# A change to a kernel

A Trainium2 kernel in raw Bass. Each change is traced through the code before it is run; then its result is given, and at the end why.

## The inputs

From the reference program:

~~~python
D_MODEL = 1024
BATCH = 1
SEQ = 256
DEPTH = 1
MIX_WIDTH = D_MODEL
CONV_CH = MIX_WIDTH // 2
RWKV_CH = MIX_WIDTH - CONV_CH
RWKV_HEAD = 64
RWKV_HEADS = RWKV_CH // RWKV_HEAD
CONV_WIDTH = 31
LORA_W = 64
LORA_A = 64
LORA_G = 128
RWKV_PROJ = 3 * RWKV_CH + LORA_W + LORA_A + LORA_G
IN_PROJ = 2 * CONV_CH + RWKV_PROJ
RWKV_SPLITS = [RWKV_CH, 2 * RWKV_CH, 3 * RWKV_CH, 3 * RWKV_CH + LORA_W, 3 * RWKV_CH + LORA_W + LORA_A]
PEER_HEADS = 8
PEER_NKEYS = 128
PEER_EXPERTS = PEER_NKEYS * PEER_NKEYS
PEER_DQ = 256
PEER_TOPK = 16
PEER_CHUNK = 128
RMS_EPS = 1e-6
LN_EPS = 1e-5
GN_EPS = 64e-5
F32 = jnp.float32
HEAD_DIM = 128
DSA_HEADS = 4
MOBA_HEADS = 4
IDX_HEADS = 8
IDX_DIM = 64
DSA_TOPK_MAX = 256
MOBA_BLOCK = 256
MOBA_TOPK = 3
D_FF = -(-8 * D_MODEL // 768) * 256
ROPE_THETA = 10000.0
EPS = 1e-6
NEG = -1e30
DSA_Q_BLOCK = 128
MOBA_Q_BLOCK = 32
DSA_W = DSA_HEADS * HEAD_DIM
MOBA_W = MOBA_HEADS * HEAD_DIM
IN_W = sum(IN_SIZES)
N_MOD = 6
def setup_inputs(seed=0):
    out = dict(first_inputs(seed))
    for name, value in second_inputs(seed + 1).items():
        if name != "x":
            out[name + "_2"] = value
    return out
def setup_inputs(seed=0):
    import zlib
    import numpy as np
    out = dict(_drawn_inputs(seed))
    spreads = {}
    factors = {'norm_mix_g': 4.509,
     'conv_dw_b': 5.268,
     'conv_ln_w': 6.759,
     'conv_ln_b': 6.914,
     'rwkv_w2': 2.905,
     'rwkv_a0': 4.147,
     'rwkv_k_k': 3.416,
     'rwkv_k_a': 3.591,
     'rwkv_gn_w': 7.424,
     'rwkv_gn_b': 7.369,
     'norm_ffn_g': 8.0,
     'g_mix_norm_2': 5.077,
     'g_ffn_norm_2': 4.07,
     'g_q_dsa_2': 8.0,
     'g_k_dsa_2': 8.0,
     'g_q_moba_2': 8.0,
     'g_k_moba_2': 8.0}
    for name, (base, spread) in spreads.items():
        noise = np.random.default_rng([zlib.crc32(name.encode()), seed]).standard_normal(out[name].shape)
        drawn = base * np.exp(spread * noise) if base else spread * noise
        out[name] = __import__('jax').numpy.asarray(drawn.astype(out[name].dtype))
    for name, factor in factors.items():
        out[name] = (out[name] * factor).astype(out[name].dtype)
    return out
~~~

## The kernel

This version passes the check below. Parts that the changes do not touch are left out, as marked.

~~~python
from contextlib import ExitStack
import numpy as np
import concourse.bass as bass
from concourse import mybir
ALU = mybir.AluOpType
ACT = mybir.ActivationFunctionType
F32 = mybir.dt.float32
U32 = mybir.dt.uint32
F32R = mybir.dt.float32r
AX_X = mybir.AxisListType.X
P = 128
D = 1024
KT = D // P
# ... lines 14 to 19 left out
C = 64
NC = T // C
# ... lines 22 to 30 left out
RING = 4
SLOT = KT * 512
# ... lines 33 to 50 left out
SLOTS = {}
# ... lines 52 to 96 left out
def build(nc, xT_in, vecs_in, consts_in, slots_in, experts_in, out):
    with ExitStack() as ctx:
        def sb(name, shape, dt=F32):
            return ctx.enter_context(nc.sbuf_tensor(name, shape, dt))
        def sem(name):
            return ctx.enter_context(nc.semaphore(name))
        psum = [ctx.enter_context(nc.psum_tensor(f"bank{i}", [P, 512], F32)) for i in range(8)]
        ring_at = -(-nc.sbuf_base // 32) * 32
        ring = sb("ring", [P, RING, SLOT])
        xT = sb("xT", [P, KT, T])
        uT = sb("uT", [P, KT, T])
        mixT = sb("mixT", [P, KT, T])
# ... lines 109 to 112 left out
        gain = sb("gain", [P, 4, KT])
        csil = sb("csil", [P, 2, KT, 32])
# ... lines 115 to 119 left out
        ring_r = nc.alloc_sbuf_tensor_at("ring_r", [P, RING, SLOT], F32R, offset=ring_at)
# ... lines 121 to 137 left out
        slot_loaded = [sem(f"slot_loaded{i}") for i in range(RING)]
        slot_used = [sem(f"slot_used{i}") for i in range(RING)]
        def slot(n, width=512, kts=KT, rounded=False):
            return (ring_r if rounded else ring)[:, n % RING, 0:kts * width].rearrange("p (k n) -> p k n", k=kts)
        def wait_slot(eng, n):
            eng.wait_ge(slot_loaded[n % RING], 16 * (n // RING + 1))
        def free_slot(ins, n):
            ins.then_inc(slot_used[n % RING], 1)
        def load_slots(eng, first, last):
            for n in range(first, min(last, NSLOTS)):
                if n >= RING:
                    eng.wait_ge(slot_used[n % RING], n // RING)
                eng.dma_start(ring[:, n % RING, :], slots_in[n]).then_inc(slot_loaded[n % RING], 16)
        def after(name, part=None):
            o, w = SLOTS[name]
            return o + (w if part is None else part) + RING
        def done(eng, ins, s, value):
            ins.then_inc(s, 1)
            eng.wait_ge(s, value)
        class Chain:
            def __init__(self, eng, s):
                self.eng, self.s, self.n = eng, s, 0
            def __call__(self, ins):
                self.n += 1
                done(self.eng, ins, self.s, self.n)
        seq_v, seq_a, seq_g = sem("seq_v"), sem("seq_a"), sem("seq_g")
        chains = {}
        def chain(key, eng, s):
            if key not in chains:
                chains[key] = Chain(eng, s)
            chains[key].eng = eng
            return chains[key]
        GV = [(0, SLOTS[n][0] + i) for n in ("ada", "ada2", "ada3") for i in range(SLOTS[n][1])]
        GV += [(1, SLOTS["mod2"][0] + i) for i in range(12)]
# ... lines 172 to 189 stand in the diff
            pe.wait_ge(gv_out, q + 1)
            for m in range(4):
                col = 4 * q + m
                ins = pe.matmul(psum[7][:, col:col + 1], mrow[:, m * P:(m + 1) * P], ones[:, 0:1],
                                start=True, stop=True)
            ins.then_inc(gv_col, 1)
        def act_mod_row(act, q):
            act.wait_ge(gv_row, q + 1)
# ... lines 198 to 204 stand in the diff
                if q > first:
                    pe_mod_cols(pe, q - 1)
            pe_mod_cols(pe, last - 1)
        c_ready, c_zero, in_ready = sem("c_ready"), sem("c_zero"), sem("in_ready")
        with nc.Block() as block:
            @block.sync
            def _(sp):
                sp.dma_start(vec[:], vecs_in).then_inc(in_ready, 16)
                load_slots(sp, 0, 2)
                sp.dma_start(con[:], consts_in).then_inc(in_ready, 16)
                sp.dma_start(xT[:], xT_in).then_inc(in_ready, 16)
                load_slots(sp, 2, after("ada"))
            @block.scalar
            def _(act):
                act.wait_ge(in_ready, 48)
                act.wait_ge(c_zero, 1)
                act.activation(csil[:, 0, :, 0], vcol("c", 0, 8), ACT.Silu).then_inc(c_ready, 1)
                act.activation(csil[:, 1, :, 0], vcol("c_2", 0, 8), ACT.Silu).then_inc(c_ready, 1)
                for q in range(4):
                    act_mod_row(act, q)
            @block.tensor
            def _(pe):
                pe.wait_ge(c_ready, 2)
                pe_mod(pe, 0, 4)
            @block.vector
            def _(dve):
                v = chain("v", dve, seq_v)
                dve.memset(csil[:], 0.0).then_inc(c_zero, 1)
                for j, e in enumerate((RMS_EPS, LN_EPS, GN_EPS, 1.0)):
                    v(dve.memset(epsc[:, j:j + 1], e))
                dve.wait_ge(in_ready, 48)
                dve.wait_ge(gv_col, 4)
                v(dve.tensor_tensor(mod1[:, 0:16], psum[7][:, 0:16], vcol("ada_b", 0, 16), ALU.add))
                v(dve.scalar_tensor_tensor(gain[:, 0, :], mod1[:, 8:16], 1.0, vcol("norm_mix_g", 0, 8), ALU.add, ALU.mult))
        if STOP == "mod":
            return
        nm_sq, nm_ms, nm_rstd, nm_n, nm_shift = (sem("nm_" + x) for x in ("sq", "ms", "rstd", "n", "shift"))
        shifted = [0]
        norms = [0]
        def inverse_root(act, dst, src, scale, eps, s, value):
            act.activation(dst, src, ACT.Ln, bias=eps, scale=scale).then_inc(s, 1)
            act.wait_ge(s, value)
            return act.activation(dst, dst, ACT.Exp, scale=-0.5)
        def act_squares(act, ready):
            for k in range(KT):
                ready(k)
                act.activation(uT[:, k, :], xT[:, k, :], ACT.Square).then_inc(nm_sq, 1)
        def pe_sum_squares(pe):
            for k in range(KT):
                pe.wait_ge(nm_sq, KT * norms[0] + k + 1)
                ins = pe.matmul(psum[0][:, 0:T], ones, uT[:, k, :], start=(k == 0), stop=(k == KT - 1))
            ins.then_inc(nm_ms, 1)
        class Norm:
# ... lines 258 to 260 left out
            def act(self, act, split):
# ... lines 262 to 265 left out
                for k in range(KT + 2):
                    if k < KT:
                        act.wait_ge(nm_n, KT * self.n + k + 1)
# ... lines 269 to 271 left out
                    if k >= 2 and k % 2:
                        act.wait_ge(nm_shift, shifted[0] - min(k, KT - 1) + k - 2)
# ... lines 274 to 276 left out
            def dve(self, dve, split):
                dve.wait_ge(nm_rstd, 2 * self.n + 2)
                for k in range(KT):
# ... lines 280 to 299 left out
        split_hi, split_lo, split_xhi, split_xlo = (sem("split_" + x) for x in ("hi", "lo", "xhi", "xlo"))
        class Split:
# ... lines 302 to 315 left out
            def weights(self, i, rounded=False):
                n, width, col, _ = self.pieces[i]
                return slot(n, width, self.kts, rounded)[:, :, col:col + P]
            def act_x_pair(self, act, k):
                act.copy(self.xh[:, k:k + 2], self.x[:, k:k + 2]).then_inc(split_xhi, 1)
# ... lines 321 to 328 left out
            def act_hi(self, act, i):
                if i < len(self.pieces):
# ... lines 331 to 333 left out
                    act.copy(self.hi[:, i % self.buffers], self.weights(i)).then_inc(split_hi, 1)
# ... lines 335 to 361 left out
        in_mm, in_ev, in_zero, in_glu = sem("in_mm"), sem("in_ev"), sem("in_zero"), sem("in_glu")
# ... lines 363 to 365 left out
        cv_acc, cv_sq, cv_mm, cv_sd, cv_out = (sem(f"cv_{x}") for x in ("acc", "sq", "mm", "sd", "out"))
        SPLIT = 8
        win = Split([(SLOTS["w_in"][0] + s, 512, col, i) for i, (s, col) in enumerate(w_in_tiles[:SPLIT])],
                    KT, uT, 10496, in_mm)
        with nc.Block() as block:
# ... lines 371 to 378 left out
            def _(pe):
                for i, (s, col) in enumerate(w_in_tiles):
# ... lines 381 to 385 left out
                    else:
# ... lines 387 to 389 left out
                        for k in range(KT):
                            ins = pe.matmul(dst, slot(n)[:, k, col:col + P], uT[:, k, :], start=(k == 0), stop=(k == KT - 1))
# ... lines 392 to 394 left out
                for ct in range(CT):
                    ins = pe.matmul(psum[0][:, 0:T], ones, mixT[:, ct, :], start=(ct == 0), stop=(ct == CT - 1))
# ... lines 397 to 403 left out
            def _(act):
                s0 = SLOTS["w_in"][0]
                mix_norm.act(act, win)
                for i in range(22):
# ... lines 408 to 410 left out
                    if i % 4 == 3 or i == 21:
                        act.sem_inc(slot_used[(s0 + i // 4) % RING], 1)
                    if i < 4:
                        ins = act.copy(ypad[:, i, TAPS - 1:], src)
                    elif i < 8:
                        ins = act.activation(mixT[:, i - 4, :], src, ACT.Sigmoid)
                    else:
                        ins = act.copy(pB[:, i - 8, 1:], src)
                    ins.then_inc(in_ev, 1)
                act.wait_ge(cv_acc, TAPS * CT + CT)
                act.activation(sqc, mixT[:, 0:CT, :], ACT.Square).then_inc(cv_sq, 1)
# ... lines 422 to 424 left out
                act.activation(mixT[:, 0:CT, :], mixT[:, 0:CT, :], ACT.Silu).then_inc(seq_a, 1)
                for q in (4, 5):
                    act_mod_row(act, q)
            @block.vector
            def _(dve):
# ... lines 430 to 434 left out
                for i in range(CT):
                    dve.wait_ge(in_ev, 5 + i)
                    dve.tensor_tensor(ypad[:, i, TAPS - 1:], ypad[:, i, TAPS - 1:], mixT[:, i, :], ALU.mult).then_inc(in_glu, 1)
                for j in range(TAPS):
                    for ct in range(CT):
                        n = j * CT + ct
                        src, wc = ypad[:, ct, j:j + T], vcol("conv_dw_w", n)
                        if j == 0:
                            dve.wait_ge(in_glu, ct + 1)
                            ins = dve.tensor_scalar(mixT[:, ct, :], src, wc, vcol("conv_dw_b", ct), ALU.mult, ALU.add)
                        else:
                            dve.wait_ge(cv_acc, n - CT + 1)
                            ins = dve.scalar_tensor_tensor(mixT[:, ct, :], src, wc, mixT[:, ct, :], ALU.mult, ALU.add)
# ... lines 448 to 451 left out
                for ct in range(CT):
                    dve.tensor_tensor(mixT[:, ct, :], mixT[:, ct, :], mean, ALU.subtract).then_inc(cv_acc, 1)
                dve.tensor_tensor(xs, pB[:, :, 0:T], pB[:, :, 1:T + 1], ALU.subtract)
                dve.wait_ge(cv_sd, 2)
                for ct in range(CT):
                    dve.wait_ge(cv_acc, TAPS * CT + ct + 1)
                    v(dve.scalar_tensor_tensor(mixT[:, ct, :], mixT[:, ct, :], vcol("conv_ln_w", ct), var,
                                               ALU.mult, ALU.mult))
                    dve.tensor_scalar(mixT[:, ct, :], mixT[:, ct, :], vcol("conv_ln_b", ct), None,
                                      ALU.add).then_inc(cv_out, 1)
# ... lines 462 to 464 left out
        BDk, BDb, BDc, BDr, BDv = (area(B0 + i * 2048, CT, NC, 2, C) for i in range(5))
        RH = area(B0 + 10240, CT, NC, 2, C)
        bS = area(B0 + 12288, CT, NC, C)
        gate = area(B0 + 13312, CT, T)
        bv = area(B0 + 14336, CT, T)
        dec = area(B0 + 15360, CT, NC, C + 1)
        T0 = area(B0 + 16400, CT, T)
        T1 = area(B0 + 17424, CT, T)
        T2, T3, T4 = uT[:, 0:4, :], uT[:, 4:8, :], mixT[:, 4:8, :]
# ... lines 474 to 476 left out
        def by_chunk(a):
            return a.rearrange("p c (n t) -> p c n t", n=NC)
        rw = {x: sem("rw_" + x) for x in ("zero", "xs", "th", "sg", "lora", "sigw", "a", "g", "ld", "L", "D", "sq",
                                          "ss", "nrm", "kap", "bs", "ks", "rs", "rk", "bonus", "gout", "ssmax")}
        with nc.Block() as block:
# ... lines 482 to 496 left out
            def _(dve):
                v = chain("v", dve, seq_v)
                for i in (12, 13, *range(12)):
                    dve.scalar_tensor_tensor(xs[:, i, :], xs[:, i, :], vcol("rwkv_mu", i), pB[:, i, 1:T + 1],
                                             ALU.mult, ALU.add).then_inc(rw["xs"], 1)
# ... lines 502 to 509 left out
                for ct in range(CT):
                    dve.tensor_tensor_scan(T3[:, ct, :], cst("chunk"), T2[:, ct, :], 0.0, ALU.mult,
                                           ALU.add).then_inc(rw["L"], 1)
                dve.wait_ge(rw["a"], CT)
                dve.wait_ge(rw["L"], CT)
                for ct in range(CT):
                    v(dve.tensor_scalar(T0[:, ct, :], T1[:, ct, :], -1.0, vcol("rwkv_k_a", ct), ALU.add, ALU.mult))
                v(dve.scalar_tensor_tensor(T0, T0, 1.0, k, ALU.add, ALU.mult))
# ... lines 518 to 524 left out
                dve.sem_inc(rw["ssmax"], 1)
# ... lines 526 to 543 left out
            def _(act):
# ... lines 545 to 554 left out
                for h in range(2):
                    act.wait_ge(rw["g"], h + 1)
                    act.copy(gate[:, 2 * h:2 * h + 2, :], psum[4 - 4 * h][:, :].rearrange("p (c t) -> p c t", c=2)
                             ).then_inc(rw["gout"], 1)
                act_mod_row(act, 6)
# ... lines 560 to 562 left out
                act.activation(bv, bv, ACT.Exp, scale=-0.5).then_inc(rw["nrm"], 1)
                act.wait_ge(rw["zero"], 1)
                for sign in (1, -1):
                    for ct in range(CT):
# ... lines 567 to 569 left out
                        act.activation(dec[:, ct, :, 1:] if sign > 0 else by_chunk(T3)[:, ct], by_chunk(T3)[:, ct],
                                       ACT.Exp, scale=float(sign)).then_inc(rw["D"], 1)
                act_mod_row(act, 7)
                act_mod_row(act, 8)
# ... lines 574 to 576 left out
                for hh in range(2):
                    s = slice(64 * hh, 64 * hh + 64)
                    act.copy(BDc[s, :, :, hh, :], RH[s, :, :, 0, :])
                    act.copy(BDr[s, :, :, hh, :], RH[s, :, :, 1, :])
                    act.copy(BDb[s, :, :, hh, :], bS[s])
                for q in (9, 10, 11):
                    act_mod_row(act, q)
            @block.tensor
            def _(pe):
                n = SLOTS["lora"][0]
                wait_slot(pe, n)
                lora = ring[:, n % RING, :]
# ... lines 589 to 605 left out
                pe_mod_row(pe, 6)
                pe.wait_ge(rw["g"], 2)
                pe.sem_inc(slot_used[n % RING], 1)
# ... lines 609 to 615 left out
                pe_mod_cols(pe, 6)
                pe_mod_row(pe, 7)
# ... lines 618 to 622 left out
                    if ct % 2:
                        ins.then_inc(rw["bonus"], 1)
                pe_mod_cols(pe, 7)
                pe_mod(pe, 8, 12)
        if STOP == "prep":
            return
        def bdm(at):
            return area(at, CT, P)
        names = ["Po", "Q", "QT", "N", "RB", "RK", "tb", "tk"]
        mat = {n: bdm(i * 512) for i, n in enumerate(names)}
        RP, WM = ([area(4608 + (2 * j + i) * 1024, CT, 2, P) for j in range(2)] for i in range(2))
        Ss = area(4096, CT, C)
        Vs = area(4352, CT, C)
        Us = area(8704, CT, C)
        Rn = area(B0 + 18448, CT, C)
        st = area(B0 + 18704, 3, NC, CT)
        yT = T0
        Ybd = uT[:, :, :].rearrange("p a (d x) -> p (a d) x", d=2).rearrange("p (c e) x -> p c e x", c=NC)
        yn = area(B0 + 17424, NC, CT, C)
        sq = area(512, NC, CT, C)
        rc_mm, rc_ev, rc_zero, rc_half, rc_sum, rc_var, rc_sd = (sem(f"rc_{x}") for x in ("mm", "ev", "zero", "half", "sum", "var", "sd"))
        def two(bank, n=P):
            return psum[bank][:, 0:2 * n].rearrange("p (c x) -> p c x", c=2)
        class Steps:
            (G1, G3, G2, TV, P2, M2, TB, TK, L1R, L1W, L2R, L2W, L3R, L3W, RN, Q_, QT_, Z_, Q2T, Y_, U_, S_,
             Y) = range(23)
            COUNT = 2 * 23
        S = Steps
        NEEDS = {S.P2: S.G3, S.M2: S.G3, S.L1R: S.M2, S.L1W: S.M2, S.L2R: S.L1W, S.L2W: S.L1W, S.L3R: S.L2W,
# ... lines 652 to 657 stand in the diff
                g = chain("g", pool, seq_g)
                for n in names:
                    if n not in ("tb", "tk"):
                        g(pool.memset(mat[n][0:64, :, C:P], 0.0))
                        g(pool.memset(mat[n][64:128, :, 0:C], 0.0))
                for a in (RP[0][:, :, 0, :], WM[0][:, :, 0, :], RP[1][:, :, 1, :], WM[1][:, :, 1, :]):
                    g(pool.memset(a[0:64, :, C:P], 0.0))
# ... lines 665 to 682 stand in the diff
                        n = base + 2 * k + h
                        need = max(n - 5, base + 2 * NEEDS[k] + h + 1 if k in NEEDS else 0, 0)
                        if need > 0:
                            pe.wait_ge(rc_ev, need)
                        return n % 6
                    def products(k, terms, n=P):
                        for h in HALVES:
                            b = begin(k, h)
                            for j in range(2):
                                for i, (l, r_) in enumerate(terms):
                                    ins = pe.matmul(psum[b][:, j * n:(j + 1) * n], l(2 * h + j), r_(2 * h + j),
                                                    start=(i == 0), stop=(i == len(terms) - 1))
                            ins.then_inc(rc_mm, 1)
                    def flip(k, src):
                        for h in HALVES:
                            b = begin(k, h)
                            for j in range(2):
                                ins = pe.transpose(psum[b][:, j * P:(j + 1) * P], src(2 * h + j), ident)
                            ins.then_inc(rc_mm, 1)
                    def both(a):
                        return lambda ct: a[:, ct].rearrange("p a x -> p (a x)")
                    def part(a, i):
                        return lambda ct: a[:, ct, i, :]
                    def bd(a):
                        return lambda ct: a[:, ct, c].rearrange("p h t -> p (h t)")
                    def m(name):
                        return lambda ct: mat[name][:, ct, :]
                    def rh(lo, hi):
                        return lambda ct: RH[:, ct, c, lo:hi, :].rearrange("p a t -> p (a t)")
                    products(S.G1, [(bd(BDb), rh(0, 2))])
                    products(S.G3, [(bd(BDc), lambda ct: bS[:, ct, c, :])], C)
                    products(S.G2, [(bd(BDk), rh(0, 2))])
                    flip(S.TV, bd(BDv))
                    products(S.P2, [(part(WM[1], 1), part(RP[1], 1))])
                    products(S.M2, [(part(RP[1], 1), part(WM[1], 1))])
                    flip(S.TB, bd(BDb))
                    flip(S.TK, bd(BDk))
                    for old, (k, kw) in enumerate(((S.L1R, S.L1W), (S.L2R, S.L2W))):
                        products(k, [(part(WM[old], 1), both(RP[old]))], 2 * P)
                        products(kw, [(part(RP[old], 1), both(WM[old]))], 2 * P)
                    products(S.L3R, [(part(WM[0], 1), part(RP[0], 0))])
                    products(S.L3W, [(part(RP[0], 1), part(WM[0], 0))])
                    products(S.RN, [(bd(BDc), lambda ct: Ss[:, ct, :]), (m("N"), lambda ct: Vs[:, ct, :])], C)
                    products(S.Q_, [(part(WM[1], 0), m("Po"))])
                    products(S.QT_, [(m("Po"), part(WM[1], 0))])
                    products(S.Z_, [(m("QT"), part(RP[1], 0))])
                    products(S.Q2T, [(m("Q"), m("QT"))])
                    products(S.Y_, [(m("Po"), part(RP[0], 0))])
                    products(S.U_, [(part(RP[1], 0), lambda ct: Rn[:, ct, :])], C)
# ... lines 732 to 755 stand in the diff
                dve.wait_ge(gv_col, 12)
                dve.tensor_tensor(mod1[:, 16:48], psum[7][:, 16:48], vcol("ada_b", 16, 32),
                                  ALU.add).then_inc(mod1_read, 1)
                dve.wait_ge(mod1_read, 1)
                v(dve.scalar_tensor_tensor(gain[:, 1, :], mod1[:, 32:40], 1.0, vcol("norm_ffn_g", 0, 8), ALU.add, ALU.mult))
                dve.wait_ge(rc_zero, 1)
                halves = [0]
                H = (slice(0, 64), slice(64, 128))
                for c in range(NC):
                    base = c * S.COUNT
                    def begin(k, h):
                        dve.wait_ge(rc_mm, base + 2 * k + h + 1)
                        return (base + 2 * k + h) % 6
                    def tiles(h):
                        return slice(2 * h, 2 * h + 2)
                    def masked(dst, bank, h, head, mask, width=P, off=0):
                        s = H[head]
                        return dve.tensor_tensor(dst[s, tiles(h), head * C:head * C + C], two(bank, width)[s, :, off:off + C],
                                                 cst(mask)[s].unsqueeze(1).to_broadcast([64, 2, C]), ALU.mult)
                    def last(ins):
                        ins.then_inc(rc_ev, 1)
                    def copy(k, dst):
                        for h in HALVES:
                            last(dve.tensor_copy(dst[:, tiles(h)], two(begin(k, h))))
                    def combine(k, dst, a, op):
                        for h in HALVES:
                            last(dve.tensor_tensor(dst[:, tiles(h)], a[:, tiles(h)], two(begin(k, h)), op))
                    def first_power(k, pw, sm, mask, width):
                        for h in HALVES:
# ... lines 785 to 812 left out
                    copy(S.P2, RP[0][:, :, 1, :])
                    copy(S.M2, WM[0][:, :, 1, :])
                    copy(S.TB, mat["tb"])
                    copy(S.TK, mat["tk"])
                    for k, a, old in ((S.L1R, RP, 0), (S.L1W, WM, 0), (S.L2R, RP, 1), (S.L2W, WM, 1)):
                        for h in HALVES:
                            b = psum[begin(k, h)][:, :].rearrange("p (c a x) -> p c a x", c=2, a=2)
                            dve.tensor_copy(a[1 - old][:, tiles(h), 1, :], b[:, :, 1, :])
                            last(dve.tensor_tensor(a[1 - old][:, tiles(h), 0, :], a[old][:, tiles(h), 0, :],
                                                   b[:, :, 0, :], ALU.add))
                    combine(S.L3R, RP[1][:, :, 0, :], RP[0][:, :, 0, :], ALU.add)
                    combine(S.L3W, WM[1][:, :, 0, :], WM[0][:, :, 0, :], ALU.add)
                    for h in HALVES:
                        last(dve.tensor_scalar(Rn[:, tiles(h)], two(begin(S.RN, h), C), -1.0, None, ALU.mult))
                    copy(S.Q_, mat["Q"])
                    copy(S.QT_, mat["QT"])
                    combine(S.Z_, RP[0][:, :, 0, :], RP[1][:, :, 0, :], ALU.subtract)
                    copy(S.Q2T, mat["Po"])
                    combine(S.Y_, RP[1][:, :, 0, :], RP[0][:, :, 0, :], ALU.add)
# ... lines 832 to 835 left out
                    for h in HALVES:
                        dve.tensor_tensor(Ss[:, tiles(h)], Ss[:, tiles(h)], two(banks[h], C), ALU.add).then_inc(rc_sum, 1)
                    for h in HALVES:
                        dve.wait_ge(rc_sum, 2 * c + h + 1)
                        last(dve.tensor_tensor(Ss[:, tiles(h)], Ss[:, tiles(h)],
                                               dec[:, tiles(h), c, C:C + 1].to_broadcast([P, 2, C]), ALU.mult))
                    for h in HALVES:
                        last(dve.tensor_copy(yn[:, c, tiles(h)], two(ybanks[h], C)))
                dve.wait_ge(rc_ev, NC * S.COUNT)
                bc = [P, NC * CT, C]
                flat = lambda a: a.rearrange("p n c i -> p (n c) i")
                mu, vr, sd = (st[:, i].rearrange("p n c -> p (n c)") for i in range(3))
                v(dve.tensor_reduce(mu, flat(yn), AX_X, ALU.add))
                v(dve.tensor_scalar(mu, mu, 1.0 / C, None, ALU.mult))
                v(dve.tensor_tensor(flat(yn), flat(yn), mu.unsqueeze(2).to_broadcast(bc), ALU.subtract))
                v(dve.tensor_tensor(flat(sq), flat(yn), flat(yn), ALU.mult))
                v(dve.tensor_reduce(vr, flat(sq), AX_X, ALU.add))
                v(dve.tensor_scalar(vr, vr, 1.0 / C, GN_EPS, ALU.mult, ALU.add))
                dve.reciprocal(vr, vr).then_inc(rc_var, 1)
                dve.wait_ge(rc_sd, 1)
                for c in range(NC):
                    for h in range(2):
                        ins = dve.tensor_tensor(Ybd[H[h], c, :, h * C:h * C + C], yn[H[h], c],
                                                st[H[h], 2, c].unsqueeze(2).to_broadcast([64, CT, C]), ALU.mult)
                    last(ins)
                for c in range(NC):
                    dve.wait_ge(rc_mm, NC * S.COUNT + c + 1)
                    y = psum[c][:, :].rearrange("p (c x) -> p c x", c=CT)
                    for h in range(2):
                        ins = dve.tensor_copy(yT[H[h], :, c * C:c * C + C], y[H[h], :, h * C:h * C + C])
                    last(ins)
                dve.wait_ge(rc_ev, NC * (S.COUNT + 2))
                for ct in range(CT):
# ... lines 869 to 888 stand in the diff
                           squares=True):
            mm, ev = sem(tag + "_mm"), sem(tag + "_ev")
            s0 = SLOTS[name][0]
            sp3 = Split([(s0 + s, width, col, i) for i, (s, col) in enumerate(tiles)], kts, rhs, at, mm, buffers,
                        x_split)
            with nc.Block() as block:
                @block.sync
                def _(sp):
                    load_slots(sp, *load)
                @block.tensor
                def _(pe):
                    for i in range(len(tiles)):
                        sp3.pe_products(pe, i, psum[i][:, 0:T], wait_x=not x_split).then_inc(mm, 1)
                    if squares:
                        pe_sum_squares(pe)
                @block.scalar
                def _(act):
                    sp3.act_hi(act, 0)
                    if not x_split:
                        sp3.act_x(act)
                    for i in range(1, LEAD):
                        sp3.act_hi(act, i)
                    for i in range(len(tiles)):
                        sp3.act_hi(act, i + LEAD)
                        if squares:
                            act.wait_ge(ev, i + 1)
                            act.activation(uT[:, i, :], xT[:, i, :], ACT.Square).then_inc(nm_sq, 1)
                @block.vector
                def _(dve):
# ... lines 918 to 922 left out
                    for i, (s, _) in enumerate(tiles):
                        sp3.dve_lo(dve, i + LEAD)
                        dve.wait_ge(mm, i + 1)
                        dve.scalar_tensor_tensor(xT[:, i, :], psum[i][:, 0:T], gates[:, i:i + 1], xT[:, i, :],
                                                 ALU.mult, ALU.add).then_inc(ev, 1)
                        if i == len(tiles) - 1 or tiles[i + 1][0] != s:
                            dve.sem_inc(slot_used[(s0 + s) % RING], 1)
        eight = [(i // 4, (i % 4) * P) for i in range(8)]
        residual_block("o1", "w_out", eight, mixT, mod1[:, 16:24], (after("mod2"), after("w_out")), 0)
# ... lines 932 to 947 left out
        keys = mixT[:, :, :].rearrange("p a (b k) -> p (a b) k", k=NKEYS)
# ... lines 949 to 962 left out
        wq_mm, wq_ev, ut_mm, ut_ev = sem("wq_mm"), sem("wq_ev"), sem("ut_mm"), sem("ut_ev")
        keys_loaded = sem("keys_loaded")
        sc_mm, sc_used, tk_ready, tk_best, tk_exp, tk_expert = (
            sem(x) for x in ("sc_mm", "sc_used", "tk_ready", "tk_best", "tk_exp", "tk_expert"))
        row_loaded = [sem(f"row_loaded{j}") for j in range(GRING)]
        rows_used, dotted, gelued, diag_ready = (sem(x) for x in ("rows_used", "dotted", "gelued", "diag_ready"))
        px_ev, px_mm, px_out = sem("px_ev"), sem("px_mm"), sem("px_out")
        wq = Split([(SLOTS["w_q"][0] + i // 4, 512, (i % 4) * P, i) for i in range(NHP)], KT, uT, 2048, wq_mm,
                   buffers=4)
        def q_tile(i):
            return slot(SLOTS["w_q"][0] + i // 4)[:, 0:TT, (i % 4) * P:(i % 4 + 1) * P]
# ... lines 974 to 977 left out
        with nc.Block() as block:
            @block.sync
            def _(sp):
                sp.dma_start(mixT[:, :, :].rearrange("p a t -> p (a t)"), slots_in[KEYS_AT][:, 0:NHP * NKEYS]
# ... lines 982 to 1044 left out
            def _(act):
# ... lines 1046 to 1049 left out
                for i in range(NHP):
                    wq.act_hi(act, i + LEAD)
                    act.wait_ge(wq_mm, i + 1)
                    act.copy(q_tile(i), psum[4 + i % 2][:, 0:T].rearrange("p (a b) -> p a b", a=TT)).then_inc(wq_ev, 1)
                    if i == 1:
                        for n in range(2 * TT):
                            act.wait_ge(ut_mm, n + 1)
                            act.copy(utok[:, n // 2, 512 * (n % 2):512 * (n % 2) + 512], psum[n][:, :]).then_inc(ut_ev, 1)
# ... lines 1058 to 1068 left out
            def _(dve):
# ... lines 1070 to 1086 left out
                def key_top(h):
                    dve.wait_ge(sc_mm, h + 1)
                    if h % 2:
                        dve.sem_inc(slot_used[(SLOTS["w_q"][0] + h // 2) % RING], 1)
                    top16(lambda j: psum[6 + h % 2][:, j * NKEYS:(j + 1) * NKEYS], lambda j: work[:, j, :],
                          lambda j: top[:, j // 2, j % 2, :], lambda j: topu[:, j // 2, j % 2, :], 2 * TT)
                    dve.sem_inc(sc_used, 1)
                    v(dve.tensor_copy(topi, topu))
                    v(dve.tensor_tensor(cand.rearrange("p t (a b) -> p t a b", a=TOPK),
                                        top[:, :, 0, :].unsqueeze(3).to_broadcast(bc),
                                        top[:, :, 1, :].unsqueeze(2).to_broadcast(bc), ALU.add))
# ... lines 1098 to 1102 left out
                def decode(h, half):
# ... lines 1104 to 1109 left out
                    v(dve.tensor_reduce(pick[:, half], hot, AX_X, ALU.add))
                def experts(h):
                    v(dve.scalar_tensor_tensor(pick[:, 0], pick[:, 0], float(NKEYS), pick[:, 1], ALU.mult, ALU.add))
                    dve.tensor_copy(picked(expert, h), pick[:, 0]).then_inc(tk_expert, 1)
                def gates(h):
                    dve.wait_ge(tk_exp, h + 1)
                    v(dve.tensor_reduce(den[:, :, 0], picked(prob, h), AX_X, ALU.add))
# ... lines 1117 to 1141 left out
                for h in range(HEADS):
                    for tt in range(TT):
                        for k in range(TOPK):
                            r = row_of(h, tt, k)
                            dve.wait_ge(row_loaded[r % GRING], 16 * (r // GRING + 1))
                            dve.tensor_tensor_reduce(rows[:, r % GRING, 0:D], rows[:, r % GRING, 0:D], utok[:, tt, :],
                                                     1.0, 0.0, ALU.mult, ALU.add, hdot[:, r:r + 1]).then_inc(dotted, 1)
# ... lines 1149 to 1165 left out
        with nc.Block() as block:
            @block.scalar
            def _(act):
                for tt in range(TT):
                    for h in range(2):
                        act.copy(ptok[:, tt, 512 * h:512 * h + 512], psum[2 * tt + h][:, :]).then_inc(px_ev, 1)
# ... lines 1172 to 1184 left out
            def _(dve):
                for k in range(KT):
                    dve.wait_ge(px_mm, k // 2 + 1)
                    dve.scalar_tensor_tensor(xT[:, k, :], psum[4 + k // 2][:, (k % 2) * T:(k % 2 + 1) * T],
                                             mod1[:, 40 + k:41 + k], xT[:, k, :], ALU.mult, ALU.add).then_inc(px_out, 1)
        if STOP == "peer":
            return
        with nc.Block() as block:
            @block.scalar
            def _(act):
# ... lines 1195 to 1197 left out
                act_squares(act, lambda k: act.wait_ge(nm_n, KT * norms[0] + k + 1))
            @block.vector
            def _(dve):
                dve.wait_ge(nm_rstd, 2 * norms[0] + 2)
                for k in range(KT):
# ... lines 1203 to 1212 left out
        sgate = area(7424, 2 * KT, T)
# ... lines 1214 to 1216 left out
        def item(kind, s, col, dst, func=ACT.Copy, scale=1.0):
            return kind, s, col, dst, func, scale
# ... lines 1219 to 1223 left out
        items += [item("weight", 4, tt, wi[:, tt, :], scale=IDX_SCALE) for tt in range(TT)]
# ... lines 1225 to 1228 left out
        i2_mm, i2_ev = sem("i2_mm"), sem("i2_ev")
        i2_feat = [n for n, it in enumerate(items) if it[0] == "feat"]
        wi2 = Split([(SLOTS["w_in2"][0] + items[n][1], 512, items[n][2], n) for n in i2_feat], KT, uT, 11552, i2_mm)
        with nc.Block() as block:
# ... lines 1233 to 1236 left out
            def _(pe):
                s0 = SLOTS["w_in2"][0]
                for n, (kind, s, col, *_) in enumerate(items):
# ... lines 1240 to 1243 left out
                    bank, w = psum[n % 8], slot(s0 + s)
# ... lines 1245 to 1247 left out
                    for half in range(2 if kind == "key" else 1):
                        for k in range(KT):
                            if kind == "key":
                                o, l, r = bank[64 * half:64 * half + 64, 0:T], w[:, k, 0:64], uT[:, k, :]
                            elif kind == "token":
# ... lines 1253 to 1255 left out
                            ins = pe.matmul(o, l, r, start=(k == 0), stop=(k == KT - 1))
                    ins.then_inc(i2_mm, 1)
            @block.scalar
            def _(act):
                s0 = SLOTS["w_in2"][0]
                mix2_norm.act(act, wi2)
                for n, (kind, s, col, dst, func, scale) in enumerate(items):
# ... lines 1263 to 1265 left out
                    if n == len(items) - 1 or items[n + 1][1] != s:
                        act.sem_inc(slot_used[(s0 + s) % RING], 1)
                    width = {"feat": T, "key": T, "token": CH, "weight": HEADS}[kind]
                    act.activation(dst, psum[n % 8][:, 0:width], func, scale=scale).then_inc(i2_ev, 1)
# ... lines 1270 to 1276 left out
        rope = slot(SLOTS["rope"][0], P, 32).rearrange("p k n -> p (k n)")
# ... lines 1278 to 1283 left out
        hr = {x: sem("hr_" + x) for x in ("sq", "mm", "iev", "sev", "rec", "nrm", "cs", "rev", "fin")}
        gains2 = ("g_q_dsa_2", "g_k_dsa_2", "g_q_moba_2", "g_k_moba_2")
        gt_mm, gt_ev = sem("gt_mm"), sem("gt_ev")
        def pe_gate(pe, n):
# ... lines 1288 to 1290 left out
            for k in range(KT):
                ins = pe.matmul(psum[4 + n % 4][:, 0:T], slot(SLOTS["gates"][0] + n // 4)[:, k, (n % 4) * P:(n % 4 + 1) * P],
                                uT[:, k, :], start=(k == 0), stop=(k == KT - 1))
            ins.then_inc(gt_mm, 1)
        def act_gates(act, first, last):
            for n in range(first, last):
                act.wait_ge(gt_mm, n + 1)
                if n % 4 == 3:
                    act.sem_inc(slot_used[(SLOTS["gates"][0] + n // 4) % RING], 1)
                act.activation(sgate[:, 8 + n, :], psum[4 + n % 4][:, 0:T], ACT.Sigmoid).then_inc(gt_ev, 1)
        with nc.Block() as block:
            @block.tensor
            def _(pe):
                wait_slot(pe, SLOTS["rope"][0])
                for g in range(GROUPS):
# ... lines 1306 to 1308 left out
                    elif 7 <= g < 15:
                        pe.wait_ge(hr["sev"], g - 6)
                    elif g >= 15:
# ... lines 1312 to 1316 left out
                    for j in range(2):
# ... lines 1318 to 1321 left out
                        elif g < 11:
# ... lines 1323 to 1330 left out
            def _(act):
                for i in range(4):
                    act.activation(rs[:, 4 * i:4 * i + 4, :], qk[:, 4 * i:4 * i + 4, :], ACT.Square).then_inc(hr["sq"], 1)
                for g in range(3, 11):
                    act.wait_ge(hr["mm"], g + 1)
                    act.activation(rs[:, 2 * g - 6:2 * g - 4, :], psum[g % 4][:, :].rearrange("p (j t) -> p j t", j=2),
                                   ACT.Ln, bias=epsc[:, 0:1], scale=1.0 / HD).then_inc(hr["sev"], 1)
                for i in range(8):
                    act.wait_ge(hr["sev"], i + 1)
                    act.activation(rs[:, 2 * i:2 * i + 2, :], rs[:, 2 * i:2 * i + 2, :], ACT.Exp,
                                   scale=-0.5).then_inc(hr["rec"], 1)
                act_gates(act, 0, 4)
            @block.vector
            def _(dve):
                wait_slot(dve, SLOTS["rope"][0])
                v = chain("v", dve, seq_v)
                def rotate(g, x, n, which, base):
# ... lines 1348 to 1351 left out
                    v(dve.tensor_tensor(t, ps, sin[which].unsqueeze(1).to_broadcast(s), ALU.mult))
                    dve.sem_inc(hr[base], 1)
                    v(dve.tensor_tensor(x, x, cos[which].unsqueeze(1).to_broadcast(s), ALU.mult))
                    dve.tensor_tensor(x, x, t, ALU.add).then_inc(hr["fin"], 1)
# ... lines 1356 to 1372 left out
        ix_mm, ix_relu, ix_acc, ix_top = sem("ix_mm"), sem("ix_relu"), sem("ix_acc"), sem("ix_top")
        width = [P * (tt + 1) for tt in range(TT)]
        with nc.Block() as block:
# ... lines 1376 to 1397 left out
            def _(dve):
                for n in range(TT * HEADS):
# ... lines 1400 to 1405 left out
                    dve.scalar_tensor_tensor(dst, relu[:, n % 4, 0:width[tt]], wi[:, tt, h:h + 1], prev,
                                             ALU.mult, ALU.add).then_inc(ix_acc, 1)
# ... lines 1408 to 1424 left out
                for tt in range(TT):
                    w = slice(0, width[tt])
                    v(dve.tensor_scalar(maskd[:, tt, w], left[:, tt, w], TAKEN / 2, NEG, ALU.is_gt, ALU.mult))
                    v(dve.tensor_tensor(maskd[:, tt, w], maskd[:, tt, w], causal[:, tt, w], ALU.add))
# ... lines 1429 to 1434 left out
        at = {x: sem("at_" + x) for x in ("s", "sm", "max", "exp", "rec", "p", "t", "pT", "o", "oT")}
# ... lines 1436 to 1438 left out
        with nc.Block() as block:
# ... lines 1440 to 1476 left out
            def _(dve):
                for n in range(NI + 1):
                    if n < NI:
# ... lines 1480 to 1484 left out
                        dve.scalar_tensor_tensor(sm[:, n % 4, 0:w], psum[n % 4][:, 0:w], HD ** -0.5, mask,
                                                 ALU.mult, ALU.add).then_inc(at["sm"], 1)
# ... lines 1487 to 1496 left out
                dve.sem_inc(slot_used[SLOTS["rope"][0] % RING], 1)
            @block.scalar
            def _(act):
                for n in range(NI + 3):
# ... lines 1501 to 1505 left out
                    if 2 <= n < NI + 2:
# ... lines 1507 to 1510 left out
                        act.copy(pT[:, m % 2, 0:w], psum[4 + m % 2][:, 0:w]).then_inc(at["pT"], 1)
                    if n >= 3:
                        b, h, tt, w = what(n - 3)
                        act.wait_ge(at["o"], n - 2)
                        act.copy(mixT[:, 4 * b + h, tt * P:(tt + 1) * P], psum[6 + (n - 3) % 2][:, 0:P]).then_inc(at["oT"], 1)
        if STOP == "attn":
            return
        merged = area(15648, KT, T)
        gated = area(17696, 4, T)
        br_mm, br_ev, br_t = sem("br_mm"), sem("br_ev"), sem("br_t")
        wbr = Split([(SLOTS["w_br"][0] + n // 8, D, (n % 8) * P, n) for n in range(16)], 4, mixT, 19840, br_mm)
        with nc.Block() as block:
# ... lines 1523 to 1537 left out
            def _(dve):
                s0 = SLOTS["w_br"][0]
                wbr.dve_start(dve)
                for n in range(16):
# ... lines 1542 to 1544 left out
                    if m == 7:
                        dve.sem_inc(slot_used[(s0 + b) % RING], 1)
# ... lines 1547 to 1550 left out
                    if b:
                        dve.wait_ge(br_ev, n + 1)
                        dve.tensor_tensor(merged[:, m, :], merged[:, m, :], dst, ALU.add).then_inc(br_t, 1)
# ... lines 1554 to 1558 left out
        gu_mm, gu_act, gu_ev = sem("gu_mm"), sem("gu_act"), sem("gu_ev")
        NGU = SLOTS["w_gu"][1]
        wgu = Split([(SLOTS["w_gu"][0] + n // 4, 512, (n % 4) * P, n) for n in range(4 * NGU)], KT, uT, 5632, gu_mm)
        ffh, ffl = area(15872, FT, T, rounded=True), area(21504, FT, T, rounded=True)
        ff_hi = sem("ff_hi")
        with nc.Block() as block:
# ... lines 1565 to 1578 left out
            def _(act):
                ffn2_norm.act(act, wgu)
                for m in range(4 * NGU):
# ... lines 1582 to 1586 left out
                    elif s:
                        n = 2 * (s - 1) + j - 2
                        act.wait_ge(gu_ev, n + 1)
                        act.copy(ffh[:, n, :], ff[:, n, :]).then_inc(ff_hi, 1)
                for n in (FT - 2, FT - 1):
                    act.wait_ge(gu_ev, n + 1)
                    act.copy(ffh[:, n, :], ff[:, n, :]).then_inc(ff_hi, 1)
            @block.vector
            def _(dve):
                ffn2_norm.dve(dve, wgu)
                for m in range(4 * NGU):
                    s, j = m // 4, m % 4
                    wgu.dve_lo(dve, m + LEAD)
                    if j >= 2:
# ... lines 1601 to 1604 left out
                        if j == 3:
                            dve.sem_inc(slot_used[(SLOTS["w_gu"][0] + s) % RING], 1)
                    elif s >= 2:
# ... lines 1608 to 1615 left out
        out_done = sem("out_done")
# ... lines 1617 to 1622 left out
def kernel(**inputs):
# ... lines 1624 to 1670 left out
    xT = np.ascontiguousarray(w["x"][0].T.reshape(KT, P, T).transpose(1, 0, 2))
# ... lines 1672 to 1675 left out
    out = nc.dram_tensor("out_dram", (P, KT, T), F32, kind="ExternalOutput").ap()
# ... lines 1677 to 1680 left out
~~~

## The check

Each version is built for the chip and then run in the instruction-level simulator with its race detector on. The run must end, and the outputs must be finite and agree with the reference within bounds. A version can fail by a data race, a semaphore race, a deadlock, NaN or inf, wrong values, a read of memory that it has not written, or a refusal by the build. The simulator fills memory that was never written with NaN and refuses most reads of bytes that still belong to an earlier tile.

## Change 1, to the kernel above

~~~diff
--- before.py
+++ after.py
@@ -172,18 +172,14 @@
         gv_row, gv_out, gv_col = sem("gv_row"), sem("gv_out"), sem("gv_col")
         mod1_read = sem("mod1_read")
         mrow = area(ARENA - 512, 512)
-        def row_bank(q):
-            return 6 if 12 <= q < 18 else 5 + q % 2
         def pe_mod_row(pe, q):
             which, n = GV[q]
             wait_slot(pe, n)
-            if 13 <= q < 18:
-                pe.wait_ge(gv_out, q)
-            elif q >= 2:
+            if q >= 2:
                 pe.wait_ge(gv_out, q - 1)
             for k in range(KT):
                 g = 32 * (k % 4)
-                ins = pe.matmul(psum[row_bank(q)][g:g + 32, :], csil[:, which, k, :], slot(n)[:, k, :],
+                ins = pe.matmul(psum[5 + q % 2][g:g + 32, :], csil[:, which, k, :], slot(n)[:, k, :],
                                 start=(k < 4), stop=(k >= 4))
             ins.then_inc(gv_row, 1)
         def pe_mod_cols(pe, q):
@@ -198,7 +194,7 @@
             act.sem_inc(slot_used[GV[q][1] % RING], 1)
             if q:
                 act.wait_ge(gv_col, q)
-            act.copy(mrow, psum[row_bank(q)][:, :]).then_inc(gv_out, 1)
+            act.copy(mrow, psum[5 + q % 2][:, :]).then_inc(gv_out, 1)
         def pe_mod(pe, first, last):
             for q in range(first, last):
                 pe_mod_row(pe, q)
@@ -652,6 +648,9 @@
                  S.L3W: S.L2W, S.Q_: S.L3W, S.QT_: S.L3W, S.Z_: S.QT_, S.Q2T: S.QT_, S.Y_: S.Q2T, S.RN: S.TV,
                  S.U_: S.Y_, S.S_: S.U_, S.Y: S.U_}
         HALVES = (0, 1)
+        gs_prod, gs_sum = sem("gs_prod"), sem("gs_sum")
+        gs_buf = mixT[:, 4:8, :].rearrange("p (b c) t -> p b (c t)", b=2)
+        SCAN_COLS = ((12, 13), (14, 15, 16), (17, 18, 19), (20, 21, 22, 23))
         with nc.Block() as block:
             @block.gpsimd
             def _(pool):
@@ -665,18 +664,22 @@
                     g(pool.memset(a[64:128, :, 0:C], 0.0))
                 g(pool.memset(Ybd, 0.0))
                 pool.memset(Ss, 0.0).then_inc(rc_zero, 1)
+                for j in range(12):
+                    for k in range(1, KT):
+                        a = 7 * j + k - 1
+                        pool.wait_ge(gs_prod, KT * j + k + 1)
+                        if a:
+                            pool.wait_ge(gs_sum, a)
+                        pool.tensor_tensor(mrow, mrow, gs_buf[:, a % 2, :], ALU.add).then_inc(gs_sum, 1)
+                    pool.wait_ge(gs_sum, 7 * (j + 1))
+                    pool.sem_inc(gv_out, 1)
             @block.sync
             def _(sp):
                 load_slots(sp, after("ada3"), after("mod2"))
             @block.tensor
             def _(pe):
-                pe_mod_row(pe, 12)
+                pe.wait_ge(rc_zero, 1)
                 pe.wait_ge(mod1_read, 1)
-                pe_mod_row(pe, 13)
-                pe_mod_cols(pe, 12)
-                pe_mod_row(pe, 14)
-                pe_mod_cols(pe, 13)
-                pe.wait_ge(rc_zero, 1)
                 for c in range(NC):
                     base = c * S.COUNT
                     def begin(k, h):
@@ -732,24 +735,17 @@
                     products(S.S_, [(m("tb"), lambda ct: Us[:, ct, :]), (m("tk"), lambda ct: Vs[:, ct, :])], C)
                     products(S.Y, [(bd(BDr), lambda ct: Ss[:, ct, :]), (m("RB"), lambda ct: Us[:, ct, :]),
                                    (m("RK"), lambda ct: Vs[:, ct, :])], C)
-                    pe_mod_cols(pe, 14 + c)
                     if c < NC - 1:
-                        pe_mod_row(pe, 15 + c)
+                        for q in SCAN_COLS[c]:
+                            pe_mod_cols(pe, q)
                 pe.wait_ge(rc_ev, NC * S.COUNT)
-                pe_mod_row(pe, 18)
-                pe_mod_row(pe, 19)
-                pe_mod_cols(pe, 18)
-                pe_mod_row(pe, 20)
                 for c in range(NC):
                     pe.wait_ge(rc_ev, NC * S.COUNT + c + 1)
                     for ct in range(CT):
                         ins = pe.transpose(psum[c][:, ct * P:(ct + 1) * P], Ybd[:, c, ct, :], ident)
                     ins.then_inc(rc_mm, 1)
-                for q in (21, 22, 23):
-                    pe_mod_cols(pe, q - 2)
-                    pe_mod_row(pe, q)
-                pe_mod_cols(pe, 22)
-                pe_mod_cols(pe, 23)
+                for q in SCAN_COLS[NC - 1]:
+                    pe_mod_cols(pe, q)
             @block.vector
             def _(dve):
                 v = chain("v", dve, seq_v)
@@ -869,20 +865,29 @@
                     v(dve.tensor_scalar(yT[:, ct, :], yT[:, ct, :], vcol("rwkv_gn_w", ct), vcol("rwkv_gn_b", ct),
                                         ALU.mult, ALU.add))
                 v(dve.tensor_tensor(yT, yT, bv, ALU.add))
+                dve.wait_ge(gv_col, 24)
                 v(dve.tensor_tensor(mixT[:, 4:8, :], yT, gate, ALU.mult))
-                dve.wait_ge(gv_col, 24)
                 v(dve.tensor_tensor(mod2[:, 0:48], psum[7][:, 48:96], vcol("b_mod_2", 0, 48),
                                   ALU.add))
                 v(dve.scalar_tensor_tensor(gain[:, 2, :], mod2[:, 8:16], 1.0, vcol("g_mix_norm_2", 0, 8), ALU.add, ALU.mult))
                 v(dve.scalar_tensor_tensor(gain[:, 3, :], mod2[:, 32:40], 1.0, vcol("g_ffn_norm_2", 0, 8), ALU.add, ALU.mult))
             @block.scalar
             def _(act):
-                for q in range(12, 19):
-                    act_mod_row(act, q)
+                for j in range(12):
+                    n = GV[12 + j][1]
+                    wait_slot(act, n)
+                    for k in range(KT):
+                        a = 7 * j + k - 1
+                        if k == 0:
+                            act.wait_ge(gv_col, 12 + j)
+                        elif a >= 2:
+                            act.wait_ge(gs_sum, a - 1)
+                        act.activation(mrow if k == 0 else gs_buf[:, a % 2, :], slot(n)[:, k, :], ACT.Copy,
+                                       scale=csil[:, 1, k, 0:1]).then_inc(gs_prod, 1)
+                    act.wait_ge(gs_prod, KT * (j + 1))
+                    act.sem_inc(slot_used[n % RING], 1)
                 act.wait_ge(rc_var, 1)
                 act.activation(st[:, 2], st[:, 1], ACT.Sqrt).then_inc(rc_sd, 1)
-                for q in range(19, 24):
-                    act_mod_row(act, q)
         if STOP == "rwkv":
             return
         def residual_block(tag, name, tiles, rhs, gates, load, at, width=512, kts=KT, buffers=6, x_split=None,
~~~

### Trace

1. Hunks in order.
- Hunk 1: `row_bank` goes; `pe_mod_row` waits `gv_out` at q-1 for every q >= 2 and writes `psum[5 + q % 2]`.
- Hunk 2: `act_mod_row` copies from that same bank into `mrow`.
- Hunk 3: new semaphores `gs_prod`, `gs_sum`; `gs_buf`, a view of `mixT[:, 4:8, :]`; `SCAN_COLS`.
- Hunk 4: the Pool queue gains 84 adds into `mrow` and 12 `sem_inc(gv_out)`. PE loses rows 12 to 14 and their columns before the scan.
- Hunk 5: PE issues columns from `SCAN_COLS[c]` after chunks 0 to 2, and the last group after the `Ybd` transposes.
- Hunk 6: DVE waits `gv_col` 24 before writing `mixT[:, 4:8, :]`. ACT forms the products for j = 0..11, and only then the square root that raises `rc_sd`.

2. Hunks 1 and 2. The remaining callers of `pe_mod_row` and `act_mod_row` use q = 0..11. For those the old `row_bank` gave 5 + q % 2 and the old wait was q-1 from q = 2. Nothing changes for them.

3. Is the arithmetic of the new rows the same? Formerly the rows in `psum` held partial sums in four partition groups, with zero rows from the zeroed columns of `csil`, and the columns matmul against `ones` summed all partitions. Now `mrow[p, n]` is the sum over k of `csil[p, 1, k, 0] * slot[p, k, n]`, and the same matmul sums over p. `GV[12..23]` all carry `which` = 1, so the index 1 in `csil[:, 1, k, 0:1]` is right. The values agree apart from rounding.

4. Shapes and legality. `mixT[:, 4:8, :]` is 4 x 256 fp32 per partition; with b=2 the view is [128, 2, 512], each half contiguous. `slot(n)[:, k, :]` is 512 wide, and so is `mrow`. The scale is a [128, 1] SBUF operand, which the Trainium skill's ScalarE page allows. The Pool add has all operands in SBUF, so its PSUM ban is not touched. No space is added.

5. Is `gs_buf` reused too early? First trips, j=0: k=0 writes `mrow` (`gs_prod` 1), k=1 has a=0 and writes half 0, k=2 has a=1 and writes half 1, k=3 has a=2 and waits `gs_sum` 1, meaning add 0 has read half 0. At j=1, k=1, a=7 waits `gs_sum` 6, meaning adds 0 to 5 are finished and half 1 is free. Generally a waits for a-1 adds, which covers add a-2. Closed by `act.wait_ge(gs_sum, a - 1)`.

6. Does Pool add before its operands are ready? For j, k it waits `gs_prod` 8j+k+1, counting product k; ScalarE is a strict FIFO queue, so the count covers the earlier products. It also waits `gs_sum` a, which orders the in-place chain on `mrow`. For a=0 there is no earlier add. `gv_out` rises only after `pool.wait_ge(gs_sum, 7 * (j + 1))`, so its `sem_inc` stands behind completed work. ACT no longer increments `gv_out` in this block, and the count starts at 12.

7. Is `mrow` overwritten while PE reads it? The k=0 product waits `act.wait_ge(gv_col, 12 + j)`. `gv_col` rises once per `pe_mod_cols`, on its last matmul, and TensorE matmuls complete in program order. At block start `gv_col` is 12, since the previous block ends with `pe_mod(pe, 8, 12)`. So product j starts only when columns 12+j-1 are finished. This closes the memory hazard, but it also ties ACT's progress to the place of the columns in PE's program.

8. Slots: `act.wait_ge(gs_prod, KT * (j + 1))` precedes `act.sem_inc(slot_used[n % RING], 1)`, so a load cannot overwrite unread weights. `wait_slot(act, n)` covers the load before the reads.

9. `psum[7]`: PE still waits `mod1_read` 1 before any column of q >= 12, so DVE's read of columns 16:48 is finished. The final DVE read of columns 48:96 still follows `gv_col` 24, and that wait now also covers the overwrite of `gs_buf` by the gate multiply.

10. Can every wait be met? NC = 256 / 64 = 4, COUNT = 46. ACT runs j=0 with `gv_col` 12. After chunk 0 PE issues columns 12 and 13: column 12 needs `gv_out` 13, available from j=0; its completion makes `gv_col` 13, which releases j=1, then column 13 makes `gv_col` 14. After chunk 1, columns 14, 15, 16 alternate with j = 2, 3, 4 the same way, ending at `gv_col` 17. After chunk 2, columns 17, 18, 19 end at `gv_col` 20. This part advances.

11. Last trips. With `gv_col` at 20, ACT completes j=8 (waits 20) and Pool raises `gv_out` to 21. ACT then takes j=9, k=0, and waits `gv_col` 21. Only column 20 raises it. After chunk 3, `if c < NC - 1` skips any columns. Column 20 stands in `for q in SCAN_COLS[NC - 1]`, which PE reaches after the transposes.

12. Can PE reach it? The first transpose needs `pe.wait_ge(rc_ev, NC * S.COUNT + c + 1)`, that is 185 for c=0. DVE has raised `rc_ev` to 184 by the scan's end, as it waits `dve.wait_ge(rc_ev, NC * S.COUNT)` itself. It then computes mean and variance, increments `rc_var`, and stops at `dve.wait_ge(rc_sd, 1)`. The increments 185 to 188 are the `last(ins)` calls of the `Ybd` loop, behind that wait.

13. Who raises `rc_sd`? Only `act.activation(st[:, 2], st[:, 1], ACT.Sqrt).then_inc(rc_sd, 1)`, which in ACT's program follows the whole j loop. ACT sits in j=9. Hence ACT waits for PE (column 20), PE for DVE (`Ybd`), DVE for ACT (`rc_sd`). The former code put the square root after row 18 and issued columns 18 around it, which left no such cycle. Could a left-out line break it? The PE and ACT code of this part is printed in full, and so is DVE's between the scan's end and `Ybd`.

14. Weighing. The buffer `gs_buf`, the riskiest new access, is well ordered for every trip that runs, and the values would be right. The cycle of steps 11 to 13 depends on no timing: every schedule stops with `gv_col` 20, `rc_ev` 184 and `rc_sd` 0. No race or illegal operand was found that would be met earlier. The forecast is a deadlock at the end of the scan block.

Verdict before the run: it deadlocks (chance of passing: 2 in 100).

### Result

The version deadlocked.

~~~text
DeadlockException: Deadlock detected!
simulate(): machine quiescent with 60 timeline(s) still parked — deadlock:
  core 0 I-1707: parked on SemWait { wait: SyncWait { sync_type: semaphore, id: 165, ant_name: Some("gs_prod"), wait_mode: sem_ge_imm, wait_value: Some(74), wait_reg: None }, receive_overhead_ns: 8 }
  core 0 I-1796: parked on SemWait { wait: SyncWait { sync_type: semaphore, id: 104, ant_name: Some("slot_used0"), wait_mode: sem_ge_imm, wait_value: Some(8), wait_reg: None }, receive_overhead_ns: 0 }
  core 0 I-2457: parked on SemWait { wait: SyncWait { sync_type: semaphore, id: 159, ant_name: Some("rc_ev"), wait_mode: sem_ge_imm, wait_value: Some(185), wait_reg: None }, receive_overhead_ns: 29 }
~~~

## Trying a fix

Steps 11 to 13 found this cycle. `gs_prod` 74 is Pool at j=9, k=1, starved by ACT waiting `gv_col` 21; `rc_ev` 185 is PE before the transposes; `slot_used0` 8 is likely SP's load wait. Columns 20 to 23 must precede the transposes.

~~~diff
--- before.py
+++ after.py
@@ -740,4 +740,6 @@
                             pe_mod_cols(pe, q)
                 pe.wait_ge(rc_ev, NC * S.COUNT)
+                for q in SCAN_COLS[NC - 1]:
+                    pe_mod_cols(pe, q)
                 for c in range(NC):
                     pe.wait_ge(rc_ev, NC * S.COUNT + c + 1)
@@ -745,6 +747,4 @@
                         ins = pe.transpose(psum[c][:, ct * P:(ct + 1) * P], Ybd[:, c, ct, :], ident)
                     ins.then_inc(rc_mm, 1)
-                for q in SCAN_COLS[NC - 1]:
-                    pe_mod_cols(pe, q)
             @block.vector
             def _(dve):
~~~

Columns 20 to 23 need only `gv_out` 21 to 24, which ACT and Pool supply as `gv_col` rises, without `rc_sd`. ACT then reaches the square root, DVE raises `rc_ev` to 185 and the transposes run. Counts and space stay the same, and the columns write only `psum[7]`. The remaining risk is a fault in the tail that the deadlock hid, such as a race on `gs_buf` or a left-out use of `mixT[:, 4:8, :]`; none is seen in the printed code. Chance of passing: 88 in 100.

The patched version passed the check.

The pass confirms that the cycle is gone and that no fault hidden behind it shows; the patched version was not run on a chip. "Columns 20 to 23 must precede the transposes" asks too much: j=11 waits `gv_col` 23, which column 22 supplies. The patch cures the fault but gives up the freedom to issue column 23 after the transposes. The reading of `slot_used0` fits the wait in `load_slots`, the only printed wait on `slot_used`, but the slot numbers stand in left-out lines.

## Why change 1 failed

A queue cannot pass a wait whose release depends on its own later work; the order of the printed lines and their semaphores settles this. Before the change ACT took the square root after row 18. Its copy of that row needed PE's row 18 and column 17, and PE issued both before the transposes. Rows 19 to 23 stood behind the square root. A chip would hang too, since the cycle is in the program's semaphores.

The trace in hindsight. Steps 11 to 13 decided it, and they hold. Step 1 is loose on one point that decides nothing: hunk 4 removes only columns 12 and 13 before the scan, since column 14 formerly stood after chunk 0. The claim in step 3 that `GV[12..23]` all carry `which` = 1 rested on slot counts in left-out lines, as did NC = 4, which uses the unprinted T; 185 = 4·46+1 supports the latter. The patched version passes with the same `gs_buf`, `mrow` and `slot_used` protocol, so the check found no fault in the ordering argued in steps 5 to 8, and the outputs agree within its bounds.

To carry over. When a change makes one engine's loop wait on another's progress and leaves a step that third parties need behind that loop, follow the last trips of every queue involved: the work that releases the loop must not stand behind what the later step releases.
